# A change to a kernel

A Trainium2 kernel in raw Bass. Each change is traced through the code before it is run; then its result is given, and at the end why.

## The inputs

From the reference program:

~~~python
D_MODEL = 1024
BATCH = 1
SEQ = 256
DEPTH = 2
D_POOL = D_MODEL // 2
POOL_WINDOWS = (2, 4, 8, 16)
N_POOL_GROUPS = len(POOL_WINDOWS)
POOL_GROUP = D_POOL // N_POOL_GROUPS
D_ATTN = D_MODEL // 2
HEAD_DIM = 64
N_HEADS = D_ATTN // HEAD_DIM
DILATED_PATTERNS = ((128, 1), (512, 4), (2048, 16))
Q_BLOCK = 128
D_IN = D_POOL + 3 * D_ATTN
D_FF = 2816
N_EXPERTS = 8
TOP_K = 2
D_FF_EXPERT = 3584
EPS = 1e-6
N_DENSE = (DEPTH + 1) // 2
N_MOE = DEPTH // 2
D_MIX = D_MODEL
N_HEADS_A = 4
N_HEADS_B = 4
N_HEADS_C = D_MIX // HEAD_DIM - N_HEADS_A - N_HEADS_B
ROPE_DIM = HEAD_DIM // 4
ROPE_THETA = 500000.0
MOBA_BLOCK = 256
MOBA_TOPK = 3
DSA_TOPK = 256
IDX_HEADS = 8
IDX_DIM = 64
N_MOD = 9
RMS_EPS = 1e-6
NEG = -1e30
D_IN_2 = sum(SPLIT_SIZES)
_drawn_inputs = setup_inputs
def setup_inputs(seed=0):
    out = dict(first_inputs(seed))
    for name, value in second_inputs(seed + 1).items():
        if name != "x":
            out[name + "_2"] = value
    return out
def setup_inputs(seed=0):
    import zlib
    import numpy as np
    out = dict(_drawn_inputs(seed))
    spreads = {}
    factors = {'b_ada_2': 2.671, 'norm_g_2': 2.771, 'qk_g_2': 8.0, 'out_g_2': 4.263}
    for name, (base, spread) in spreads.items():
        noise = np.random.default_rng([zlib.crc32(name.encode()), seed]).standard_normal(out[name].shape)
        drawn = base * np.exp(spread * noise) if base else spread * noise
        out[name] = __import__('jax').numpy.asarray(drawn.astype(out[name].dtype))
    for name, factor in factors.items():
        out[name] = (out[name] * factor).astype(out[name].dtype)
    return out
~~~

## The kernel

This version passes the check below. Parts that the changes do not touch are left out, as marked.

~~~python
from contextlib import ExitStack
import concourse.bass as bass
import numpy as np
from concourse import mybir
P = 128
T = 256
D = 1024
KB = D // P
TT = T // P
D_FF = 2816
D_FFX = 3584
NE = 8
NS = 4
TILE = 3072
FB = TILE // KB // P
COLS = FB * P
HD = 64
N_MOD = 9
EPS = 1e-6
# ... lines 20 to 22 left out
MODB = N_MOD * KB
# ... lines 24 to 32 left out
ADA_PER = 2 * MODB // 4
ADA_SLOTS = 4
ADA_FFN = (0, 2, 3, 4)
MOD_BATCH = {5: 1, 6: 2, 7: 2, 8: 3, 9: 4, 10: 4}
STREAM = [IN1, OUTP, FF, IN1, OUTP, NE * FX] + [FF, IN2, OUTP, FF] * 2
STARTS = [sum(STREAM[:i]) for i in range(len(STREAM) + 1)]
N_TILES = STARTS[-1]
# ... lines 40 to 45 stand in the diff
CONST = {}
_at = 0
# ... lines 48 to 52 left out
    _at += _w
N_CONST = _at
# ... lines 55 to 64 stand in the diff
    ALU = mybir.AluOpType
    ACT = mybir.ActivationFunctionType
    AX = mybir.AxisListType.X
    ctx = ExitStack()
    with ctx:
        def sb(name, shape, dtype=fp32):
            return ctx.enter_context(nc.sbuf_tensor(name, shape, dtype))
        def sem(name):
            return ctx.enter_context(nc.semaphore(name))
        w_parts = sb("w_parts", [P, 2, 2, TILE], fp32r)
        w_hi, w_lo = w_parts[:, 0], w_parts[:, 1]
        ring = sb("ring", [P, NS, TILE])
        xT = sb("xT", [P, KB, T])
        hT = sb("hT", [P, KB, T])
        cat = hT
        a_hi = sb("a_hi", [P, KB, T], fp32r)
        a_lo = sb("a_lo", [P, KB, T], fp32r)
        sq = sb("sq", [P, KB, T])
        proj = sb("proj", [P, 21, T])
# ... lines 84 to 93 left out
        cat_sq = branch[:, 0:KB * T].rearrange("p (k t) -> p k t", k=KB)
# ... lines 95 to 98 left out
        norm_s = pT[:, 0:2, :, :].rearrange("p a k t -> p a (k t)")
# ... lines 100 to 115 left out
        wide = ctx.enter_context(nc.sbuf_tensor("wide", [P, 1], mybir.dt.int32))
        mod = sb("mod", [P, 2, MODB])
# ... lines 118 to 121 left out
        ones = sb("ones", [P, P])
        cst = sb("cst", [P, N_CONST])
        vec = sb("vec", [P, N_VEC])
# ... lines 125 to 129 left out
        def V(name, i=0, n=None):
            a, w = VEC[name]
            return vec[:, a + i:a + i + (n or 1)]
        ps = ctx.enter_context(nc.psum_tensor("ps", [P, 8, 512], fp32))
        Y = ps[:, 0:4, :].rearrange("p b (h t) -> p (b h) t", h=2)
        SS = ps[:, 6, :]
        tile_in = [sem(f"tile_in{s}") for s in range(NS)]
        tile_used = sem("tile_used")
        hi_ready = sem("hi_ready")
        split_ready = sem("split_ready")
        split_used = sem("split_used")
        ah_ready = sem("ah_ready")
        as_ready = sem("as_ready")
        ada_in = [sem(f"ada_in{s}") for s in range(ADA_SLOTS)]
# ... lines 144 to 146 left out
        loaded = sem("loaded")
        stored = sem("stored")
# ... lines 149 to 158 stand in the diff
        gu_ready = sem("gu_ready")
        sg_ready = sem("sg_ready")
        hid_ready = sem("hid_ready")
        in_ready = sem("in_ready")
        in_copied = sem("in_copied")
# ... lines 164 to 174 left out
        pt_copied = sem("pt_copied")
        o_ready = sem("o_ready")
# ... lines 177 to 183 stand in the diff
        route_exp_in = sem("route_exp_in")
        route_exp = sem("route_exp")
# ... lines 186 to 220 left out
        hid_top = sem("hid_top")
        mod_step = sem("mod_step")
# ... lines 223 to 229 stand in the diff
        root_ready = sem("root_ready")
        spread_ready = sem("spread_ready")
# ... lines 232 to 248 left out
        def after(engine, name, instruction):
            counts[name] += 1
            instruction.then_inc(chain[name], 1)
            engine.wait_ge(chain[name], counts[name])
# ... lines 253 to 257 left out
        UP = 2 * KB * P
# ... lines 259 to 264 left out
        UNITS_BEFORE = [0]
        for m in range(4):
            UNITS_BEFORE.append(UNITS_BEFORE[-1] + sum(in_units(m)))
        def up_part(c):
            return 2 * c - 1 if c else 0
# ... lines 270 to 283 left out
        def wait_unit(engine, m, u):
            i, last = unit_tile(m, u)
            if last:
# ... lines 287 to 292 stand in the diff
            for dst, src in ((vec[:, :], vectors), (xT[:, :, :], x_in), (cst[:, :], consts),
                             (wp[:, :, :], wpool), (wr[:, :, :], wrouter)):
                sp.dma_start(dst, src).then_inc(loaded, 16)
            def load(s, i):
                sp.dma_start(ring[:, s, :], wstream[i]).then_inc(tile_in[s], 16)
# ... lines 298 to 312 left out
        def _(pool):
            nc.gpsimd.memset(ones[:, :], 1.0).then_inc(const_set, 1)
# ... lines 315 to 317 left out
            pool.wait_ge(const_set, 4)
# ... lines 319 to 335 stand in the diff
                for i, step in enumerate((1, 2, 4, 8)):
                    dst = win[i % 2]
                    after(pool, "pool", nc.gpsimd.tensor_tensor(
                        dst[:, i:4, 16:16 + T], src[:, i:4, 16:16 + T],
                        src[:, i:4, 16 - step:16 - step + T], ALU.add))
                    after(pool, "pool", nc.gpsimd.tensor_scalar(
                        sq[:, i, 16:T], dst[:, i, 32:16 + T], 0.5 / step, None, ALU.mult))
                    after(pool, "pool", nc.gpsimd.tensor_tensor(
                        sq[:, i, 0:16], dst[:, i, 16:32], C("invcnt")[:, i * 16:(i + 1) * 16], ALU.mult))
                    src = dst
                nc.gpsimd.tensor_tensor(sq[:, 0:4, :], sq[:, 0:4, :], upad[:, :, 16:16 + T],
                                        ALU.subtract).then_inc(d_ready, 1)
            def softmax_units(m):
                for i in range(5):
                    if i < 4:
                        u, nk = 4 * m + i, P * (i % 2 + 1)
                        pool.wait_ge(max_ready, u + 1)
                        at = 16 * (u % 2)
                        nc.gpsimd.tensor_tensor(sm2[u % 2][:, :, 0:nk], sm2[u % 2][:, :, 0:nk],
                                                small[:, at:at + 4].unsqueeze(2).broadcast_to([P, 4, nk]),
                                                ALU.subtract).then_inc(sub_ready, 1)
                    if i > 0:
                        u, nk = 4 * m + i - 1, P * ((i - 1) % 2 + 1)
                        pool.wait_ge(rden_ready, u + 1)
                        at = 16 * (u % 2) + 8
                        nc.gpsimd.tensor_tensor(sm2[u % 2][:, :, 0:nk], sm2[u % 2][:, :, 0:nk],
                                                small[:, at:at + 4].unsqueeze(2).broadcast_to([P, 4, nk]),
                                                ALU.mult).then_inc(p_ready, 1)
            def ropes(m):
                n = len(PAIRS) * (m - 2)
                for i, (b, w) in enumerate(PAIRS):
                    pool.wait_ge(rot_ready, n + i + 1)
                    nc.gpsimd.tensor_tensor(proj[:, b:b + w, :], proj[:, b:b + w, :],
                                            C("cos").unsqueeze(1).broadcast_to([P, w, T]), ALU.mult)\
                        .then_inc(cos_ready, 1)
            def sticks(m):
                n = 8 * (m - 2)
                for h in range(9):
                    if h < 8:
                        pool.wait_ge(sp_ready, n + h + 1)
                        nc.gpsimd.tensor_tensor(st_d[:, h % 2, 2, :], st_d[:, h % 2, 0, :],
                                                C("strict"), ALU.mult).then_inc(spm_ready, 1)
                    if h > 0:
                        g = h - 1
# ... lines 380 to 421 stand in the diff
                            act.wait_ge(mod_done, MOD_BATCH[n])
                        shift = mod[:, (n - 5) // 3, 3 * ((n - 5) % 3) * KB + k:
# ... lines 424 to 429 stand in the diff
                    nc.scalar.activation(a_hi[:, k, :], src[:, k, :], ACT.Copy).then_inc(ah_ready, 1)
            def hi(stage, i, a, b):
                act.wait_ge(tile_in[(STARTS[stage] + i) % NS], 16 * ((STARTS[stage] + i) // NS + 1))
                q = SPLITS[stage] + i
                nc.scalar.activation(w_hi[:, q % 2, a:b], ring[:, (STARTS[stage] + i) % NS, a:b], ACT.Copy)\
                    .then_inc(hi_ready, 1)
            def hi_tile(stage, i):
                if i < STREAM[stage]:
                    q = SPLITS[stage] + i
                    if q >= 2:
                        act.wait_ge(split_used, q - 1)
                    for h in range(2):
                        hi(stage, i, h * TILE // 2, (h + 1) * TILE // 2)
# ... lines 443 to 445 left out
            def in_copies(m):
# ... lines 447 to 449 left out
                for b in range(feats):
                    wait_unit(act, m, b)
                    src = ps[:, u % 4, 0:T]
                    if m < 2 and b < 4:
                        dst, scale = upad[:, b, 16:16 + T], 1.0
                    else:
                        isq = (4 <= b < 8) if m < 2 else (13 <= b < 17)
                        dst, scale = proj[:, b, :], (HD ** -0.5 if isq else 1.0)
                    nc.scalar.activation(dst, src, ACT.Copy, scale=scale).then_inc(in_copied, 1)
                    u += 1
                    if b % FB == FB - 1:
# ... lines 461 to 470 stand in the diff
                    for tt in range(TT):
                        wait_unit(act, m, u - UNITS_BEFORE[m])
                        nc.scalar.activation(vtok[:, tt, at:at + w], ps[:, u % 4, 0:w], ACT.Copy)\
                            .then_inc(in_copied, 1)
# ... lines 475 to 479 left out
            def softmax_units(m, block0):
                for i in range(5):
# ... lines 482 to 486 left out
                    if i > 0:
# ... lines 488 to 497 left out
                        nc.scalar.activation(
                            cat[:, b:b + 2, tt * P:(tt + 1) * P],
                            ps[:, 4 + u % 2, 0:T].rearrange("p (b t) -> p b t", b=2), ACT.Copy)\
# ... lines 501 to 518 stand in the diff
            def mixer1(m):
# ... lines 520 to 527 left out
            def mixer2(m):
# ... lines 529 to 537 left out
                for h in range(9):
# ... lines 539 to 548 left out
                    if h > 0:
# ... lines 550 to 553 left out
                        nc.scalar.activation(st_d[:, g % 2, 3, :], st_d[:, g % 2, 1, :], ACT.Exp,
                                             scale=-1.0).then_inc(a_exp, 1)
                        if g % 2 and h >= 3:
# ... lines 557 to 574 stand in the diff
                def chunk(c, r=0, last=False):
# ... lines 576 to 610 left out
            def moe_first():
                act.wait_ge(split_used, SPLITS[MOE_STAGE])
                for n in range(2):
                    for half in range(2):
                        up_hi_half(n, 0, half)
                down_hi(0, 0)
# ... lines 617 to 671 left out
            def moe():
                act.wait_ge(wide_ready, 1)
                is_wide = nc.scalar.value_load(wide[0:1, 0:1], min_val=0, max_val=1)
                with nc.scalar.If(is_wide == 1):
# ... lines 676 to 688 stand in the diff
            for i in range(4):
                act.wait_ge(ht_ready, i + 1)
                nc.scalar.activation(htok[:, i // 2, (i % 2) * 512:(i % 2 + 1) * 512], ps[:, 4 + i % 2, :],
                                     ACT.Copy).then_inc(ht_copied, 1)
# ... lines 693 to 726 stand in the diff
                                                       ALU.mult, ALU.mult).then_inc(h_ready, 1)
                    elif n == 4:
                        nc.vector.scalar_tensor_tensor(xT[:, k, :], xT[:, k, :], V("final", k),
                                                       norm_s[:, 1, :], ALU.mult, ALU.mult)\
                            .then_inc(x_ready, 1)
                    else:
# ... lines 733 to 758 stand in the diff
                nc.vector.tensor_tensor(w_lo[:, q, a:b], ring[:, (STARTS[stage] + i) % NS, a:b],
                                        w_hi[:, q, a:b], ALU.subtract).then_inc(split_ready, 1)
                if free:
                    dve.wait_ge(split_ready, n + 1)
                    dve.sem_inc(tile_used, 1)
            def lo_tiles(stage, tiles):
# ... lines 765 to 776 stand in the diff
                        ins = nc.vector.scalar_tensor_tensor(xT[:, k, :], Y[:, k, :],
                                                             hg[:, gate, k:k + 1], xT[:, k, :],
                                                             ALU.mult, ALU.add)
                    ins.then_inc(x_ready, 1)
            def softmax_units(m, masks, mults, meanwhile=None):
                for i in range(5):
# ... lines 783 to 797 left out
                    if i > 0:
# ... lines 799 to 805 left out
                        after(dve, "dve", nc.vector.tensor_reduce(small[:, at + 4:at + 8], buf[:, :, 0:nk],
                                                                  AX, ALU.add))
                        nc.vector.reciprocal(small[:, at + 8:at + 12], small[:, at + 4:at + 8])\
# ... lines 809 to 820 stand in the diff
                    two = sq.rearrange("p (g k) t -> p g k t", g=2)
                    dve.wait_ge(csq_ready, m + 1)
                    after(dve, "dve", nc.vector.tensor_tensor(two[:, :, 0:2, :], two[:, :, 0:2, :],
# ... lines 824 to 835 stand in the diff
                    else:
                        g, root = V("out_g", (m - 2) * KB + k), Y[:, k, :]
# ... lines 838 to 844 stand in the diff
                lo(stage, j, h * TILE // 2, (h + 1) * TILE // 2, 2 * (SPLITS[stage] + j) + h, h == 1)
# ... lines 846 to 850 left out
            def mixer2(m):
# ... lines 852 to 858 stand in the diff
                    nc.vector.scalar_tensor_tensor(proj[:, b, :], proj[:, b, :],
# ... lines 860 to 990 left out
            def moe_first():
                for n in range(2):
                    for half in range(2):
                        up_lo_half(n, 0, half)
                down_lo(0, 0, xdown_first)
# ... lines 996 to 1046 left out
                def add(n_e, r, half, bank):
                    dve.wait_ge(ys_ready, r * 2 + (2 * n_e + half + 1))
                    x4 = xT[:, 4 * half:4 * half + 4, :]
                    dve.wait_ge(ys_added, r * 2 + (2 * n_e + half + 1))
                    nc.vector.tensor_tensor(x4, x4, ps[:, bank:bank + 2, :].rearrange("p b (h t) -> p (b h) t", h=2),
                                            ALU.add).then_inc(ys_added, 1)
# ... lines 1053 to 1139 left out
            def modulation(g):
# ... lines 1141 to 1144 left out
                for n in ((0,), (1, 2), (3,), (4, 5))[g]:
                    l, j = divmod(n, 3)
                    scale = mod[:, l, (3 * j + 1) * KB:(3 * j + 2) * KB]
                    nc.vector.scalar_tensor_tensor(gs[:, n, :], scale, 1.0, V("norm_g", n * KB, KB),
                                                   ALU.add, ALU.mult).then_inc(mod_step, 1)
                    nc.vector.tensor_scalar(hg[:, n, :], mod[:, l, (3 * j + 2) * KB:(3 * j + 3) * KB],
                                            1.0 if j == 1 else 0.5, None, ALU.mult).then_inc(mod_step, 1)
                if g == 0:
                    for i in range(0, 8):
                        nc.vector.tensor_scalar(qkg[:, i:i + 1], V("qk_g", i),
                                                HD ** -0.5 if i % 2 == 0 else 1.0, None, ALU.mult)\
# ... lines 1156 to 1186 stand in the diff
        def _(pe):
            mm = nc.tensor.matmul
            pe.wait_ge(loaded, 16 * 5)
            pe.wait_ge(const_set, 4)
            def mm3(o, stationary, moving, start, stop):
                mm(o, stationary[0], moving[0], start=start, stop=False, skip_group_check=True)
                mm(o, stationary[0], moving[1], start=False, stop=False, skip_group_check=True)
                return mm(o, stationary[1], moving[0], start=False, stop=stop, skip_group_check=True)
            def parts(stage, i, a, b):
                q = (SPLITS[stage] + i) % 2
                return w_hi[:, q, a:b], w_lo[:, q, a:b]
            def wait_half(stage, i, k):
                if k % (KB // 2) == 0:
                    pe.wait_ge(split_ready, 2 * (SPLITS[stage] + i) + k // (KB // 2) + 1)
# ... lines 1201 to 1226 stand in the diff
                        last = unit_tile(m, u - UNITS_BEFORE[m])[1]
                        ins.then_inc(split_used if last else in_ready, 1)
# ... lines 1229 to 1241 left out
            def outproj(m):
                stage = IN_STAGE[m] + 1
                for i in range(OUTP):
                    for b in range(min(FB, KB - i * FB)):
                        for k in range(KB):
                            if b == 0:
                                wait_half(stage, i, k)
                                if i == 0:
                                    wait_input(f"c{m}", k)
# ... lines 1251 to 1257 stand in the diff
                    pe.wait_ge(s_used, u)
                for h in range(4):
# ... lines 1260 to 1392 left out
            def ffn(f, n, norm_n):
# ... lines 1394 to 1409 stand in the diff
                    pe.wait_ge(split_ready, r * 2 + (2 * q0 + down_part(c, n) + 1))
                    for d in range(KB):
                        at = UP + d * P
# ... lines 1413 to 1418 stand in the diff
                for c in range(1, lead):
# ... lines 1420 to 1611 left out
def _proj_tiles(w):
    f = w.shape[1]
    n = -(-f // COLS)
    w = np.pad(w, ((0, 0), (0, n * COLS - f)))
# ... lines 1616 to 1626 stand in the diff
    return np.asarray(v).reshape(-1, P).T
# ... lines 1628 to 1630 left out
        at, w = CONST[name]
# ... lines 1632 to 1658 left out
    inv = np.float32(500000.0) ** (-np.arange(0, 16, 2, dtype=np.float32) / np.float32(16))
# ... lines 1660 to 1671 left out
def kernel(**inputs):
# ... lines 1673 to 1676 left out
    at = 0
    def add(tiles):
        nonlocal at
        stream[at:at + len(tiles)] = tiles
        at += len(tiles)
    for l in range(2):
        add(_proj_tiles(a["w_in"][l]))
        add(_proj_tiles(a["w_out"][l]))
        if l == 0:
# ... lines 1686 to 1692 stand in the diff
            w, np.cumsum([256, 256, 256, 256, 256, 256, 512, 64, 8, 512, 512]), axis=1)
# ... lines 1694 to 1701 left out
    cat_g = np.concatenate([np.concatenate([a["pool_scale"][l], a["attn_gain"][l]]) for l in range(2)])
# ... lines 1703 to 1709 stand in the diff
        "astream": astream,
# ... lines 1711 to 1725 left out
~~~

## The check

Each version is built for the chip and then run in the instruction-level simulator with its race detector on. The run must end, and the outputs must be finite and agree with the reference within bounds. A version can fail by a data race, a semaphore race, a deadlock, NaN or inf, wrong values, a read of memory that it has not written, or a refusal by the build. The simulator fills memory that was never written with NaN and refuses most reads of bytes that still belong to an earlier tile.

## Change 1, to the kernel above

~~~diff
--- before.py
+++ after.py
@@ -40,6 +40,8 @@
 IN_STAGE = (0, 3, 7, 11)
 FFN_STAGE = (2, 5, 6, 9, 10, 13)
 MOE_STAGE = 5
+HEADS = {0: 0, 1: 2, 2: 3, 5: 6, 6: 7, 7: 9, 8: 10, 9: 11, 10: 13}
+HEAD_AT = {n: i for i, n in enumerate(HEADS)}
 SPLITS = [STARTS[i] - (STREAM[MOE_STAGE] if i > MOE_STAGE else 0) for i in range(len(STREAM) + 1)]
 SPLIT_INPUTS = ["n0", "c0", "n1", "n2", "c1", "n5", "n6", "c2", "n7", "n8", "n9", "c3", "n10"]
 Y_STAGE = (1, 2, 4, 5, 6, 8, 9, 10, 12, 13)
@@ -55,10 +57,11 @@
 VEC = {}
 _at = 0
 for _n, _w in (("norm_mix", 2 * KB), ("norm_ffn", 2 * KB), ("final", KB), ("cat_g", 2 * KB),
-               ("norm_g", 6 * KB), ("out_g", 2 * KB), ("qk_g", 8), ("b_ada", 2 * MODB)):
+               ("norm_g", 6 * KB), ("out_g", 2 * KB), ("qk_g", 8), ("b_ada", 2 * MODB), ("eps", 1)):
     VEC[_n] = (_at, _w)
     _at += _w
 N_VEC = _at
+EPS_AT = VEC["eps"][0]
 def build(nc, x_in, wstream, astream, crow, wpool, wrouter, vectors, consts, out):
     fp32 = mybir.dt.float32
     fp32r = mybir.dt.float32r
@@ -149,10 +152,11 @@
         const_set = sem("const_set")
         x_ready = sem("x_ready")
         sq_ready = sem("sq_ready")
-        sqsum_ready = sem("sqsum_ready")
         csqsum_ready = sem("csqsum_ready")
         ss_ready = sem("ss_ready")
-        var_ready = sem("var_ready")
+        head_hi = sem("head_hi")
+        head_lo = sem("head_lo")
+        y_done = sem("y_done")
         std_ready = sem("std_ready")
         normed = sem("normed")
         h_ready = sem("h_ready")
@@ -177,7 +181,6 @@
         o_copied = sem("o_copied")
         csq_ready = sem("csq_ready")
         css_ready = sem("css_ready")
-        cvar_ready = sem("cvar_ready")
         cstd_ready = sem("cstd_ready")
         cat_ready = sem("cat_ready")
         logit_ready = sem("logit_ready")
@@ -223,7 +226,6 @@
         mod_done = sem("mod_done")
         qsq_ready = sem("qsq_ready")
         qss_ready = sem("qss_ready")
-        qvar_ready = sem("qvar_ready")
         qstd_ready = sem("qstd_ready")
         qk_ready = sem("qk_ready")
         rot_ready = sem("rot_ready")
@@ -287,6 +289,19 @@
                 engine.wait_ge(split_used, i + 1)
             else:
                 engine.wait_ge(in_ready, not_last[m, u])
+        def head_part(n, half):
+            wide = UP if HEADS[n] in FFN_STAGE else TILE
+            return slice(half * wide // 2, (half + 1) * wide // 2)
+        Y_COUNT = {}
+        done = 0
+        for stage in Y_STAGE:
+            if stage == MOE_STAGE:
+                continue
+            for k in range(KB):
+                last = k == KB - 1 or (stage not in FFN_STAGE and k % FB == FB - 1)
+                done += not last
+                Y_COUNT[stage, k] = (last, SPLITS[stage + 1] if stage in FFN_STAGE
+                                     else SPLITS[stage] + k // FB + 1) if last else (last, done)
         block = ctx.enter_context(nc.Block())
         @block.sync
         def _(sp):
@@ -319,17 +334,25 @@
             pool.wait_ge(loaded, 16 * 5)
             def row():
                 pool.dma_start(silu_row, crow).then_inc(crow_in, 16)
-            def ada_stream(g, more):
+            def ada_stream(g):
                 at = g * ADA_PER
                 for i in range(ADA_SLOTS):
                     if at:
                         pool.wait_ge(ada_used, at)
                     pool.dma_start(ada_w[:, i, :], astream[at + i]).then_inc(ada_in[i], 16)
-                with nc.gpsimd.Fori(1, more * ADA_PER // ADA_SLOTS) as r:
+                with nc.gpsimd.Fori(1, ADA_PER // ADA_SLOTS) as r:
                     for i in range(ADA_SLOTS):
                         pool.wait_ge(ada_used, r * ADA_SLOTS + (at + i - ADA_SLOTS + 1))
                         pool.dma_start(ada_w[:, i, :], astream[bass.ds(r * ADA_SLOTS + (at + i), 1), :, :]
                                        .rearrange("a p n -> p (a n)")).then_inc(ada_in[i], 16)
+            def head(n):
+                stage = HEADS[n]
+                s, q = STARTS[stage] % NS, SPLITS[stage] % 2
+                for half in range(2):
+                    at = head_part(n, half)
+                    pool.wait_ge(head_hi, 2 * HEAD_AT[n] + half + 1)
+                    nc.gpsimd.tensor_tensor(w_lo[:, q, at], ring[:, s, at], w_hi[:, q, at], ALU.subtract)\
+                        .then_inc(head_lo, 1)
             def windows(m):
                 pool.wait_ge(in_copied, UNITS_BEFORE[m] + 4)
                 src = upad
@@ -380,42 +403,61 @@
                         pool.wait_ge(a_exp, n + g + 1)
                         nc.gpsimd.tensor_tensor(st_d[:, g % 2, 3, :], st_d[:, g % 2, 3, :],
                                                 C("strict"), ALU.mult).then_inc(a_ready, 1)
-            for m in range(2):
-                windows(m)
-                softmax_units(m)
-                if m == 0:
-                    pool.wait_ge(as_ready, KB * (SPLIT_INPUTS.index("c0") + 1))
-                    row()
-                    ada_stream(0, 1)
+            head(0)
+            windows(0)
+            softmax_units(0)
+            head(1)
+            row()
+            ada_stream(0)
+            head(2)
+            windows(1)
+            softmax_units(1)
             pool.wait_ge(x_ready, KB * 4)
             row()
-            ada_stream(1, 1)
-            for m in range(2, 4):
-                ropes(m)
-                sticks(m)
-                softmax_units(m)
-                if m == 2:
-                    pool.wait_ge(as_ready, KB * (SPLIT_INPUTS.index("c2") + 1))
-                    row()
-                    ada_stream(2, 2)
+            head(5)
+            ada_stream(1)
+            head(6)
+            ropes(2)
+            sticks(2)
+            softmax_units(2)
+            head(7)
+            row()
+            ada_stream(2)
+            head(8)
+            ada_stream(3)
+            head(9)
+            ropes(3)
+            sticks(3)
+            softmax_units(3)
+            head(10)
         @block.scalar
         def _(act):
             act.wait_ge(loaded, 16 * 5)
             act.wait_ge(const_set, 4)
-            def norm(n, meanwhile=None):
-                for i in range(4):
+            def head(n, half):
+                stage, at = HEADS[n], head_part(n, half)
+                q = SPLITS[stage]
+                act.wait_ge(tile_in[STARTS[stage] % NS], 16 * (STARTS[stage] // NS + 1))
+                if q >= 2:
+                    act.wait_ge(split_used, q - 1)
+                nc.scalar.activation(w_hi[:, q % 2, at], ring[:, STARTS[stage] % NS, at], ACT.Copy)\
+                    .then_inc(head_hi, 1)
+            def norm(n):
+                if n in HEADS:
+                    head(n, 0)
+                for k in range(KB):
                     if n:
-                        act.wait_ge(x_ready, KB * (n - 1) + 2 * i + 2)
-                    nc.scalar.activation(sq[:, 2 * i:2 * i + 2, :], xT[:, 2 * i:2 * i + 2, :],
-                                         ACT.Square).then_inc(sq_ready, 1)
-                if meanwhile:
-                    meanwhile()
-                act.wait_ge(var_ready, n + 1)
-                nc.scalar.activation(norm_s[:, 0, :], norm_s[:, 0, :], ACT.Sqrt).then_inc(std_ready, 1)
-                if n < 5:
-                    if n < 3:
-                        split_input(f"n{n}", hT, h_ready, KB * n)
-                else:
+                        act.wait_ge(x_ready, KB * (n - 1) + k + 1)
+                    nc.scalar.activation(sq[:, k, :], xT[:, k, :], ACT.Square, scale=D ** -0.5)\
+                        .then_inc(sq_ready, 1)
+                act.wait_ge(ss_ready, n + 1)
+                nc.scalar.activation(norm_s[:, 0, :], SS[:, 0:T], ACT.Sqrt, bias=V("eps")).then_inc(std_ready, 1)
+                if n in HEADS:
+                    head(n, 1)
+                    act.sem_inc(hi_ready, 1 if HEADS[n] in FFN_STAGE else 2)
+                if n < 3:
+                    split_input(f"n{n}", hT, h_ready, KB * n)
+                elif n >= 5:
                     for k in range(KB):
                         act.wait_ge(normed, KB * (n - 5) + k + 1)
                         if k == 0:
@@ -424,6 +466,13 @@
                                     3 * ((n - 5) % 3) * KB + k + 1]
                         nc.scalar.activation(a_hi[:, k, :], sq[:, k, :], ACT.Identity, bias=shift)\
                             .then_inc(ah_ready, 1)
+                if n in HEADS:
+                    stage = HEADS[n]
+                    if stage in FFN_STAGE:
+                        act.wait_ge(split_used, SPLITS[stage])
+                        hi(stage, 1, 0, UP)
+                    else:
+                        hi_tile(stage, 1)
             def split_input(name, src, ready, before):
                 for k in range(KB):
                     act.wait_ge(ready, before + k + 1)
@@ -461,10 +510,11 @@
                         hi_tile(stage, b // FB + 2)
                     if m >= 2 and b == 8:
                         act.wait_ge(in_copied, UNITS_BEFORE[m] + 8)
-                        nc.scalar.activation(sq[:, :, :], proj[:, 0:8, :], ACT.Square).then_inc(qsq_ready, 1)
+                        nc.scalar.activation(sq[:, :, :], proj[:, 0:8, :], ACT.Square, scale=HD ** -0.5)\
+                            .then_inc(qsq_ready, 1)
                     if m >= 2 and b == 17:
-                        act.wait_ge(qvar_ready, m - 1)
-                        nc.scalar.activation(norm_s[0:16, 0, :], norm_s[0:16, 0, :], ACT.Sqrt)\
+                        act.wait_ge(qss_ready, m - 1)
+                        nc.scalar.activation(norm_s[0:16, 0, :], SS[0:16, 0:T], ACT.Sqrt, bias=vec[0:16, EPS_AT:EPS_AT + 1])\
                             .then_inc(qstd_ready, 1)
                 at = 0
                 for w in (IN1_V if m < 2 else IN2_V):
@@ -501,18 +551,19 @@
                             .then_inc(o_copied, 1)
                         if m >= 2 and tt == 1:
                             act.wait_ge(o_copied, u + 1)
-                            nc.scalar.activation(cat_sq[:, b:b + 2, :], cat[:, b:b + 2, :], ACT.Square)\
+                            nc.scalar.activation(cat_sq[:, b:b + 2, :], cat[:, b:b + 2, :], ACT.Square, scale=HD ** -0.5)\
                                 .then_inc(csq_ready, 1)
             def cat_norm(m):
                 if m < 2:
                     act.wait_ge(o_copied, 4 * (m + 1))
                     act.wait_ge(z_copied, 2 * (m + 1))
                     nc.scalar.activation(sq[:, :, :], cat[:, :, :], ACT.Square).then_inc(csq_ready, 1)
-                act.wait_ge(cvar_ready, m + 1)
+                act.wait_ge(css_ready, m + 1)
                 if m < 2:
-                    nc.scalar.activation(sq[:, 0:2, :], sq[:, 0:2, :], ACT.Sqrt).then_inc(cstd_ready, 1)
+                    nc.scalar.activation(sq[:, 0:2, :], SS.rearrange("p (b t) -> p b t", b=2), ACT.Sqrt,
+                                         scale=1.0 / 512, bias=V("eps")).then_inc(cstd_ready, 1)
                 else:
-                    nc.scalar.activation(norm_s[0:16, 0, :], norm_s[0:16, 0, :], ACT.Sqrt)\
+                    nc.scalar.activation(norm_s[0:16, 0, :], SS[0:16, 0:T], ACT.Sqrt, bias=vec[0:16, EPS_AT:EPS_AT + 1])\
                         .then_inc(cstd_ready, 1)
                 split_input(f"c{m}", cat, cat_ready, KB * m)
                 hi_outproj(IN_STAGE[m] + 1)
@@ -557,18 +608,14 @@
                             copy_sticks(m, (h - 1) // 2 - 1)
                 copy_sticks(m, 3)
                 act.wait_ge(co_copied, 4 * (m - 1))
-                nc.scalar.activation(cat_sq[:, 4:8, :], cat[:, 4:8, :], ACT.Square).then_inc(csq_ready, 1)
+                nc.scalar.activation(cat_sq[:, 4:8, :], cat[:, 4:8, :], ACT.Square, scale=HD ** -0.5)\
+                    .then_inc(csq_ready, 1)
                 softmax_units(m, 0)
                 cat_norm(m)
             def copy_sticks(m, pair):
                 act.wait_ge(co_ready, 8 * (m - 2) + 2 * pair + 2)
                 nc.scalar.activation(cat[:, 4 + pair, :], ps[:, 4 + pair % 2, 0:T], ACT.Copy)\
                     .then_inc(co_copied, 1)
-            def hi_first(f):
-                stage = FFN_STAGE[f]
-                for c in range(2):
-                    act.wait_ge(split_used, SPLITS[stage] + c - 1)
-                    hi(stage, c, 0, UP)
             def ffn(f, n):
                 base, stage = chunks_before(f), FFN_STAGE[f]
                 q0, i0 = SPLITS[stage], STARTS[stage]
@@ -676,13 +723,11 @@
                     moe_wide()
                 with nc.scalar.Else():
                     moe_fast()
-            def tiles_first(stage):
-                return lambda: [hi_tile(stage, i) for i in range(2)]
-            norm(0, tiles_first(0))
+            norm(0)
             mixer1(0)
-            norm(1, lambda: hi_first(0))
+            norm(1)
             ffn(0, FF)
-            norm(2, tiles_first(IN_STAGE[1]))
+            norm(2)
             mixer1(1)
             norm(3)
             moe_first()
@@ -693,34 +738,27 @@
             act.wait_ge(route_exp_in, 1)
             nc.scalar.activation(rt[:, 8, :, 0:1], rt[:, 7, :, 0:1], ACT.Exp).then_inc(route_exp, 1)
             moe()
-            norm(4, lambda: hi_first(2))
+            norm(4)
             for l in range(2):
-                norm(5 + 3 * l, (lambda: hi_first(4)) if l else None)
+                norm(5 + 3 * l)
                 ffn(2 + 2 * l, FF)
-                norm(6 + 3 * l, tiles_first(IN_STAGE[2 + l]))
+                norm(6 + 3 * l)
                 mixer2(2 + l)
-                norm(7 + 3 * l, lambda: hi_first(3 + 2 * l))
+                norm(7 + 3 * l)
                 ffn(3 + 2 * l, FF)
         @block.vector
         def _(dve):
             dve.wait_ge(loaded, 16 * 5)
             dve.wait_ge(const_set, 4)
-            def mean_eps(dst, src, inv, signal):
-                nc.vector.tensor_scalar(dst, src, inv, EPS, ALU.mult, ALU.add).then_inc(signal, 1)
-            def norm(n, meanwhile=None, later=None):
-                for i in range(1, 4):
-                    dve.wait_ge(sq_ready, 4 * n + i + 1)
-                    after(dve, "dve", nc.vector.tensor_tensor(sq[:, 0:2, :], sq[:, 0:2, :],
-                                                              sq[:, 2 * i:2 * i + 2, :], ALU.add))
-                nc.vector.tensor_tensor(sq[:, 0, :], sq[:, 0, :], sq[:, 1, :], ALU.add)\
-                    .then_inc(sqsum_ready, 1)
-                if meanwhile:
-                    meanwhile()
-                dve.wait_ge(ss_ready, n + 1)
-                mean_eps(norm_s[:, 0, :], SS[:, 0:T], 1.0 / D, var_ready)
+            def norm(n):
+                if n >= 5:
+                    s_at = lambda k: 3 * ((n - 5) % 3) * KB + k
+                    e = SPLIT_INPUTS.index(f"n{n}")
+                elif n < 3:
+                    e = SPLIT_INPUTS.index(f"n{n}")
                 dve.wait_ge(std_ready, n + 1)
                 after(dve, "dve", nc.vector.reciprocal(norm_s[:, 1, :], norm_s[:, 0, :]))
-                for k in range(KB):
+                def scaled(k):
                     if n < 4:
                         g = V("norm_ffn" if n % 2 else "norm_mix", (n // 2) * KB + k)
                         nc.vector.scalar_tensor_tensor(hT[:, k, :], xT[:, k, :], g, norm_s[:, 1, :],
@@ -733,26 +771,44 @@
                         nc.vector.scalar_tensor_tensor(sq[:, k, :], xT[:, k, :],
                                                        gs[:, n - 5, k:k + 1], norm_s[:, 1, :],
                                                        ALU.mult, ALU.mult).then_inc(normed, 1)
-                if n not in (3, 4):
-                    split_input(f"n{n}", hT if n < 3 else sq)
-                if later:
-                    later()
-            def split_input(name, src):
-                e = SPLIT_INPUTS.index(name)
-                n = int(name[1:])
+                def rest(k):
+                    dve.wait_ge(ah_ready, KB * e + k + 1)
+                    if n >= 5:
+                        dve.wait_ge(normed, KB * (n - 5) + k + 1)
+                        at = s_at(k)
+                        nc.vector.scalar_tensor_tensor(
+                            a_lo[:, k, :], sq[:, k, :], mod[:, (n - 5) // 3, at:at + 1], a_hi[:, k, :],
+                            ALU.add, ALU.subtract).then_inc(as_ready, 1)
+                    else:
+                        dve.wait_ge(h_ready, KB * n + k + 1)
+                        nc.vector.tensor_tensor(a_lo[:, k, :], hT[:, k, :], a_hi[:, k, :],
+                                                ALU.subtract).then_inc(as_ready, 1)
+                if n in (3, 4):
+                    for k in range(KB):
+                        scaled(k)
+                else:
+                    scaled(0)
+                    for k in range(1, KB):
+                        scaled(k)
+                        rest(k - 1)
+                    rest(KB - 1)
+                if n in HEADS:
+                    stage = HEADS[n]
+                    dve.wait_ge(head_lo, 2 * HEAD_AT[n] + 2)
+                    if stage in FFN_STAGE:
+                        dve.sem_inc(split_ready, 1)
+                        lo(stage, 1, 0, UP, 2 * SPLITS[stage] + 1, False)
+                    else:
+                        dve.sem_inc(split_ready, 2)
+                        dve.sem_inc(tile_used, 1)
+                        lo_tiles(stage, [1])
+            def split_cat(m):
+                e = SPLIT_INPUTS.index(f"c{m}")
                 for k in range(KB):
                     dve.wait_ge(ah_ready, KB * e + k + 1)
-                    if name[0] == "n" and n >= 5:
-                        dve.wait_ge(normed, KB * (n - 5) + k + 1)
-                        at = 3 * ((n - 5) % 3) * KB + k
-                        ins = nc.vector.scalar_tensor_tensor(
-                            a_lo[:, k, :], src[:, k, :], mod[:, (n - 5) // 3, at:at + 1], a_hi[:, k, :],
-                            ALU.add, ALU.subtract)
-                    else:
-                        dve.wait_ge(h_ready if name[0] == "n" else cat_ready, KB * n + k + 1)
-                        ins = nc.vector.tensor_tensor(a_lo[:, k, :], src[:, k, :], a_hi[:, k, :],
-                                                      ALU.subtract)
-                    ins.then_inc(as_ready, 1)
+                    dve.wait_ge(cat_ready, KB * m + k + 1)
+                    nc.vector.tensor_tensor(a_lo[:, k, :], cat[:, k, :], a_hi[:, k, :],
+                                            ALU.subtract).then_inc(as_ready, 1)
             def lo(stage, i, a, b, n, free):
                 dve.wait_ge(hi_ready, n + 1)
                 q = (SPLITS[stage] + i) % 2
@@ -765,12 +821,10 @@
                 for i in tiles:
                     for h in range(2):
                         lo(stage, i, h * TILE // 2, (h + 1) * TILE // 2, 2 * (SPLITS[stage] + i) + h, h == 1)
-            def lo_first(f, c):
-                stage = FFN_STAGE[f]
-                lo(stage, c, 0, UP, 2 * SPLITS[stage] + up_part(c), False)
             def residual(r, gate=None):
-                dve.wait_ge(split_used, SPLITS[Y_STAGE[r] + 1])
                 for k in range(KB):
+                    last, count = Y_COUNT[Y_STAGE[r], k | 1]
+                    dve.wait_ge(split_used if last else y_done, count)
                     if gate is None:
                         ins = nc.vector.tensor_tensor(xT[:, k, :], xT[:, k, :], Y[:, k, :], ALU.add)
                     else:
@@ -809,12 +863,8 @@
                             .then_inc(rden_ready, 1)
                         if meanwhile and i < 4:
                             meanwhile(i)
-            def head_roots(sums_ready, n, var_ready_, std_ready_, meanwhile=None):
-                dve.wait_ge(sums_ready, n)
-                mean_eps(norm_s[0:16, 0, :], SS[0:16, 0:T], 1.0 / HD, var_ready_)
-                if meanwhile:
-                    meanwhile()
-                dve.wait_ge(std_ready_, n)
+            def head_roots(rooted, n):
+                dve.wait_ge(rooted, n)
                 nc.vector.reciprocal(norm_s[0:16, 1, :], norm_s[0:16, 0, :]).then_inc(root_ready, 1)
             def cat_norm(m):
                 if m < 2:
@@ -824,12 +874,10 @@
                                                               two[:, :, 2:4, :], ALU.add))
                     nc.vector.tensor_tensor(two[:, :, 0, :], two[:, :, 0, :], two[:, :, 1, :], ALU.add)\
                         .then_inc(csqsum_ready, 1)
-                    dve.wait_ge(css_ready, m + 1)
-                    mean_eps(sq[:, 0:2, :], SS.rearrange("p (b t) -> p b t", b=2), 1.0 / 512, cvar_ready)
                     dve.wait_ge(cstd_ready, m + 1)
                     after(dve, "dve", nc.vector.reciprocal(sq[:, 0:2, :], sq[:, 0:2, :]))
                 else:
-                    head_roots(css_ready, m + 1, cvar_ready, cstd_ready)
+                    head_roots(cstd_ready, m + 1)
                 for k in range(KB):
                     if m < 2:
                         g, root = V("cat_g", m * KB + k), sq[:, k // 4, :]
@@ -838,7 +886,7 @@
                         dve.wait_ge(spread_ready, KB // 2 * (2 * (m - 2) + 1) + k // 2 + 1)
                     nc.vector.scalar_tensor_tensor(cat[:, k, :], cat[:, k, :], g, root,
                                                    ALU.mult, ALU.mult).then_inc(cat_ready, 1)
-                split_input(f"c{m}", cat)
+                split_cat(m)
                 lo_tiles(IN_STAGE[m] + 1, range(2, OUTP))
             def lo_outproj(m, j, h):
                 stage = IN_STAGE[m] + 1
@@ -852,7 +900,8 @@
                 l = m - 2
                 tiles = STREAM[IN_STAGE[m]]
                 lo_tiles(IN_STAGE[m], range(2, 7))
-                head_roots(qss_ready, l + 1, qvar_ready, qstd_ready, lambda: lo_tiles(IN_STAGE[m], [7]))
+                lo_tiles(IN_STAGE[m], [7])
+                head_roots(qstd_ready, l + 1)
                 lo_tiles(IN_STAGE[m], range(8, tiles))
                 for b in range(8):
                     dve.wait_ge(spread_ready, KB * l + b // 2 + 1)
@@ -1156,31 +1205,28 @@
                             .then_inc(mod_step, 1)
                 dve.wait_ge(mod_step, 8 + 2 * (1, 3, 4, 6)[g])
                 dve.sem_inc(mod_done, 1)
-            def tiles_first(stage):
-                return [lambda i=i: lo_tiles(stage, [i]) for i in range(2)]
-            def chunks_first(f):
-                return [lambda c=c: lo_first(f, c) for c in range(2)]
-            norm(0, *tiles_first(0))
+            norm(0)
             mixer1(0)
             residual(0)
-            norm(1, *chunks_first(0))
+            norm(1)
             ffn(0, FF)
             residual(1)
-            norm(2, *tiles_first(IN_STAGE[1]))
+            norm(2)
             mixer1(1)
             residual(2)
-            norm(3, later=moe_first)
+            norm(3)
+            moe_first()
             router()
             moe()
-            norm(4, *chunks_first(2))
+            norm(4)
             for l in range(2):
-                norm(5 + 3 * l, *(chunks_first(4) if l else ()))
+                norm(5 + 3 * l)
                 ffn(2 + 2 * l, FF)
                 residual(4 + 3 * l, 3 * l)
-                norm(6 + 3 * l, *tiles_first(IN_STAGE[2 + l]))
+                norm(6 + 3 * l)
                 mixer2(2 + l)
                 residual(5 + 3 * l, 3 * l + 1)
-                norm(7 + 3 * l, *chunks_first(3 + 2 * l))
+                norm(7 + 3 * l)
                 ffn(3 + 2 * l, FF)
                 residual(6 + 3 * l, 3 * l + 2)
         @block.tensor
@@ -1201,26 +1247,41 @@
             def wait_input(name, k):
                 pe.wait_ge(as_ready, KB * SPLIT_INPUTS.index(name) + k + 1)
             def norm(n):
-                pe.wait_ge(sqsum_ready, n + 1)
-                mm(SS[:, 0:T], ones[:, :], sq[:, 0, :], start=True, stop=True).then_inc(ss_ready, 1)
+                for k in range(KB):
+                    pe.wait_ge(sq_ready, KB * n + k + 1)
+                    ins = mm(SS[:, 0:T], ones[:, :], sq[:, k, :], start=k == 0, stop=k == KB - 1)
+                ins.then_inc(ss_ready, 1)
+            def wait_head(n, k):
+                if k % (KB // 2) == 0:
+                    pe.wait_ge(head_lo, 2 * HEAD_AT[n] + k // (KB // 2) + 1)
+                wait_input(f"n{n}", k)
             def wait_h(n, k):
                 pe.wait_ge(h_ready, KB * n + k + 1)
             def inproj(m, n):
                 u = UNITS_BEFORE[m]
                 stage = IN_STAGE[m]
                 feats = IN1_F if m < 2 else IN2_F
-                for i in range(feats):
+                for b in range(FB):
+                    if u + b >= 4:
+                        pe.wait_ge(in_copied, u + b - 3)
+                for k in range(KB):
+                    wait_head(n, k)
+                    for b in range(FB):
+                        at = k * COLS + b * P
+                        ins = mm3(ps[:, (u + b) % 4, 0:T], parts(stage, 0, at, at + P),
+                                  (a_hi[:, k, :], a_lo[:, k, :]), k == 0, k == KB - 1)
+                        if k == KB - 1:
+                            ins.then_inc(split_used if b == FB - 1 else in_ready, 1)
+                u += FB
+                for i in range(1, feats):
                     if m >= 2 and i == 5:
                         pe.wait_ge(qsq_ready, m - 1)
                         head_sums(qss_ready, sq, range(KB))
                     for b in range(FB):
-                        if u >= 4:
-                            pe.wait_ge(in_copied, u - 3)
+                        pe.wait_ge(in_copied, max(u - 3, 1))
                         for k in range(KB):
                             if b == 0:
                                 wait_half(stage, i, k)
-                                if i == 0:
-                                    wait_input(f"n{n}", k)
                             at = k * COLS + b * P
                             ins = mm3(ps[:, u % 4, 0:T], parts(stage, i, at, at + P),
                                       (a_hi[:, k, :], a_lo[:, k, :]), k == 0, k == KB - 1)
@@ -1251,7 +1312,7 @@
                             at = k * COLS + b * P
                             ins = mm3(Y[:, i * FB + b, :], parts(stage, i, at, at + P),
                                       (a_hi[:, k, :], a_lo[:, k, :]), k == 0, k == KB - 1)
-                    ins.then_inc(split_used, 1)
+                        ins.then_inc(split_used if Y_COUNT[stage, i * FB + b][0] else y_done, 1)
             def scores(u, tt, qb, kb):
                 nk = P * (tt + 1)
                 if u:
@@ -1394,16 +1455,17 @@
                 base, stage = chunks_before(f), FFN_STAGE[f]
                 q0 = SPLITS[stage]
                 def up(c, r=0):
-                    pe.wait_ge(split_ready, r * 2 + (2 * q0 + up_part(c) + 1))
+                    if c:
+                        pe.wait_ge(split_ready, r * 2 + (2 * q0 + up_part(c) + 1))
                     if base + c >= 2:
                         pe.wait_ge(hid_ready, r + (base + c - 1))
-                    for g in range(2):
-                        for k in range(KB):
-                            if c == 0 and g == 0:
-                                wait_input(f"n{norm_n}", k)
-                            at = (g * KB + k) * P
-                            ins = mm3(ps[:, 4 + c % 2, g * T:(g + 1) * T], parts(stage, c, at, at + P),
-                                      (a_hi[:, k, :], a_lo[:, k, :]), k == 0, k == KB - 1)
+                    for k, g in [(k, g) for k in range(KB) for g in range(2)] if c == 0 else \
+                            [(k, g) for g in range(2) for k in range(KB)]:
+                        if c == 0 and g == 0:
+                            wait_head(norm_n, k)
+                        at = (2 * k + g) * P
+                        ins = mm3(ps[:, 4 + c % 2, g * T:(g + 1) * T], parts(stage, c, at, at + P),
+                                  (a_hi[:, k, :], a_lo[:, k, :]), k == 0 and (c > 0 or g == 0), k == KB - 1)
                     ins.then_inc(gu_ready, 1)
                 def down(c, r=0):
                     pe.wait_ge(hid_ready, r + (base + c + 1))
@@ -1413,6 +1475,8 @@
                         ins = mm3(Y[:, d, :], parts(stage, c, at, at + P),
                                   (hid_hi[:, c % 2, :], hid_lo[:, c % 2, :]),
                                   c == 0 and d % 2 == 0, c == n - 1)
+                        if c == n - 1 and d < KB - 1:
+                            ins.then_inc(y_done, 1)
                     ins.then_inc(split_used, 1)
                 lead, rounds = ffn_loop(n)
                 up(0)
@@ -1616,11 +1680,6 @@
     return w.reshape(KB, P, n, COLS).transpose(2, 1, 0, 3).reshape(n, P, TILE)
 def _ffn_tiles(wg, wu, wd):
     n = wg.shape[1] // P
-    g = wg.reshape(KB, P, n, P).transpose(2, 1, 0, 3).reshape(n, P, D)
-    u = wu.reshape(KB, P, n, P).transpose(2, 1, 0, 3).reshape(n, P, D)
-    return np.concatenate([g, u, wd.reshape(n, P, D)], axis=2)
-def _moe_tiles(wg, wu, wd):
-    n = wg.shape[1] // P
     gu = np.stack([w.reshape(KB, P, n, P).transpose(2, 1, 0, 3) for w in (wg, wu)], axis=3)
     return np.concatenate([gu.reshape(n, P, 2 * D), wd.reshape(n, P, D)], axis=2)
 def _col(v):
@@ -1686,7 +1745,7 @@
             add(_ffn_tiles(a["ffn_wg"][0], a["ffn_wu"][0], a["ffn_wd"][0]))
         else:
             for e in range(NE):
-                add(_moe_tiles(a["moe_wg"][0, e], a["moe_wu"][0, e], a["moe_wd"][0, e]))
+                add(_ffn_tiles(a["moe_wg"][0, e], a["moe_wu"][0, e], a["moe_wd"][0, e]))
     for l in range(2):
         w = a["w_in_2"][l]
         qa, ka, va, qb, kb, vb, qi, ki, wi, qc, kc, vc = np.split(
@@ -1703,7 +1762,7 @@
     qk = np.concatenate([np.tile(a["qk_g_2"], (1, 1, 2)).reshape(-1)])
     vectors = np.concatenate([_col(v) for v in (
         a["norm_mix"], a["norm_ffn"], a["final_norm"], cat_g, a["norm_g_2"], a["out_g_2"], qk,
-        a["b_ada_2"])], axis=1)
+        a["b_ada_2"], np.full(P, EPS, np.float32))], axis=1)
     host = {
         "x_in": a["x"][0].T.reshape(KB, P, T).transpose(1, 0, 2),
         "wstream": stream,
~~~

### Trace

1. Hunks in order.
- `HEADS`, `HEAD_AT`; new `"eps"` column of `vec`, `EPS_AT`.
- Semaphores: `sqsum_ready`, `var_ready`, `cvar_ready`, `qvar_ready` go; `head_hi`, `head_lo`, `y_done` come.
- `head_part`, `Y_COUNT`.
- Pool: `ada_stream(g)` loses `more`; `head(n)` writes `w_lo`; new call order.
- ScalarE: `head` writes `w_hi`; per-k Square into `sq`; Sqrt reads `SS` (bank 6) with bias; scales on the q and cat squares; `hi_first` goes.
- VectorE: `mean_eps` goes; `norm` interleaves `scaled` and `rest`; `split_cat`; `residual` waits per k; `head_roots`.
- TensorE: 8-matmul `norm`; k-outer first tile of `inproj`; `y_done` in `outproj` and `down`; `up` interleaved.
- Host: one FFN layout, eps column.

2. Constants. TILE = 3072, FB = 3072/8/128 = 3, COLS = 384, UP = 2048. OUTP covers KB = 8 blocks in 3 tiles. The eps column arrives with the `vec` DMA, and ScalarE waits on `loaded` ≥ 80 first. `_col` of 128 values gives [128, 1]. `vec` is written before any bias read.

3. Operand legality. Pool `head` touches only SBUF: `w_lo`, `ring`, `w_hi`. Its output is fp32r; the Trainium skill does not say whether GpSimd may write float32r, so a build refusal stays a possibility only. Sqrt takes a PSUM input with an SBUF pointer bias, which the Trainium skill page "ScalarE activation tables: per-element evaluation and per-set limits" allows. The 16-partition forms pair `SS[0:16]` with `vec[0:16]`.

4. Counts of `hi_ready` and `split_ready`. Take n = 0, stage 0. ScalarE adds 2 to `hi_ready`, then `hi_tile(0, 1)` brings 3 and 4. VectorE waits `head_lo` ≥ 2, adds 2 to `split_ready`, and `lo_tiles(0, [1])` waits for 3 and 4. For an FFN stage with q0 = SPLITS: one added, then `hi(stage, 1, 0, UP)` gives 2q0+2, and `lo(..., 2 * SPLITS[stage] + 1, False)` waits n+1 = 2q0+2. This equals the old `up_part(1)` = 1. Norm 4 formerly did stage 6; norm 5 now does, with `HEADS[5]` = 6. The counts agree.

5. May the bare `act.sem_inc(hi_ready, ...)` release a reader early? It carries no completion of the `head(n, 1)` copy just before it. The first consumer waits for 2q+3, or 2q0+2 in an FFN, which needs the attached increment of a later copy. VectorE's two `sem_inc` follow `dve.wait_ge(head_lo, 2 * HEAD_AT[n] + 2)`, so the ring slot is freed only after pool has read both halves. Closed.

6. Overwrite of `w_hi` and `w_lo`. `head` waits `split_used` ≥ q−1, so tile q−2 is consumed; pool follows through `head_hi`. Halves match the PE's `wait_head`: half of TILE is 1536 = 4·384, and half of UP is 1024 = (2·4+0)·128. k = 0 and k = 4 wait for 2·HEAD_AT+1 and +2.

7. `up(0)` in one bank. The first matmul (k=0, g=0) has start set; g=1 at k=0 has none. The Trainium skill page "PSUM — Partial Sum Buffer" states that the first start clears the bits of the whole bank, so g=1 finds clear bits on columns 256:512 and overwrites. The values hold. For c > 0, g=1 starts after g=0 has ended. The host layout `(2 * k + g) * P` matches the stacked tiles; the ScalarE and VectorE chunk bodies are left out.

8. `Y_COUNT` for stage 1. k=0,1 give `y_done` 1,2; k=2 is last with SPLITS+1; k=3,4 give 3,4; k=5 is last; k=6 gives 5; k=7 is last with SPLITS+3. `residual` waits on `k | 1`: k=0,1 wait for 2, k=2,3 for 3, k=4,5 for SPLITS+2, k=6,7 for SPLITS+3. Each pair shares a bank, and matmuls finish in program order, so both halves are complete before the read. FFN stage 2 gives 6 to 12 and `down` increments 7 times. Did `c == n - 1` fall inside the hardware loop? `ffn_loop` is left out.

9. First tile of `inproj`. It uses three banks (u+b)%4, each started at k=0, after `in_copied` ≥ u+b−3. For m=0, u=3 waits `max(0, 1)` = 1. Completion follows b = 0, 1, 2, the same increments as before.

10. `sq` in the new norm. ScalarE writes `sq[:, k, :]`; the PE reads it after `sq_ready` ≥ 8n+k+1. `scaled` rewrites `sq` for n ≥ 5 after `std_ready`, which follows `ss_ready`, attached to the last matmul. Norm 5 follows norm 4: its squares wait on `x_ready`, raised after `std_ready` 5, so earlier reads are done. `SS` is rewritten by norm 5 after that same chain. The scales give sum/D and sum/HD as before.

11. Is the new Sqrt in `cat_norm` (m < 2) safe? It writes `sq[:, 0:2, :]` after `css_ready`, so after the PE read of the sums, and after VectorE's adds through `csqsum_ready`. Closed.

12. The q-norm Sqrt at `b == 17` now waits only on `qss_ready` and writes `norm_s[0:16, 0, :]`. `norm_s` aliases `pT`. The last reader was norm 6's reciprocal, which precedes `normed`, on which ScalarE waited. The bank 6 read collides with nothing printed: later spread matmuls, and what the PE issues after them, follow `root_ready`, which follows `qstd_ready`. `head_sums` and the spread are left out.

13. Removed pool waits. `pool.wait_ge(as_ready, ... "c0")` guarded `row()` and `ada_stream(0)`, whose `silu_row` and `ada_w` definitions are left out. `head(1)` now stands there. It waits on `head_hi` 3, 4; 3 is issued after `split_input("c0")` and `hi_outproj`; 4 follows `ss_ready` ≥ 2, which follows `residual(0)` and so all of `split_cat(0)`. The order is stronger than before. `head(7)` covers c2 the same way.

14. Deadlock from the pool order? `ada_stream(0)` blocks on `ada_used` until it is consumed during ffn(0), then `head(2)` runs. `head(5)` needs ScalarE's `head(5, 1)`, which precedes its `mod_done` wait of batch 1, streamed earlier. `row()` before `head(5)` is unchanged in place. `ada_stream(1)` starts after `head(5)`, and is consumed in ffn(2) per `ADA_FFN` = (0, 2, 3, 4). The old stream could start only after norm 4 and now starts slightly later. `ada_stream(2)` belongs to ffn(3), then `head(8)`, then `ada_stream(3)`, which waits `ada_used` ≥ 108 and is consumed in ffn(4). Norm 8 needs batch 3 only, norm 9 batch 4. No cycle among the printed lines.

15. ScalarE after norm: `act.wait_ge(split_used, SPLITS[stage])` needs the previous stage finished, which `residual` k=7 already required. In VectorE, `rest(k - 1)` waits on `ah_ready`, which needs nothing of VectorE past `scaled(k - 1)`, issued earlier. `a_lo` and `a_hi` writes follow `std_ready`, after all `x_ready`, after the last matmul of the previous stage.

16. Early `residual`. It reads banks 0 to 2 while the PE still writes later banks, which differ. It writes `xT[:, k, :]`, last read in the previous norm. Squares into `sq` for norm 1 may start while outproj runs; outproj reads only `a_hi`, `a_lo` and weights, and `cat_norm`'s `sq` reads precede `x_ready` through `cat_ready` waits in `split_cat`. For FFN stages, whether hidden buffers alias `sq` is left out; VectorE's chunk work precedes `residual`, but the last `down` reads `hid_hi` and `hid_lo` while Squares start, so an alias there cannot be excluded or shown.

17. Weighing. No printed line gives a certain fault. Possible ones rest on unseen lines: an alias under the early Squares, and the fp32r write on pool. The riskiest new access is the early read of `Y`, closed by `Y_COUNT[Y_STAGE[r], k | 1]`. The forecast is a pass, with a data race the next most likely outcome.

Verdict before the run: it passes the check (chance of passing: 57 in 100).

### Result

The version passed the check. It also gave the right result on a Trainium2 chip.

## Why change 1 passed

A near version failed with a data race:

~~~text
PsumBankConflict: PSUM bank conflict (core 0): DVE READ(ps) and the earlier PE WRITE(ps) both use PSUM bank 1, partitions 0-31, and nothing orders them: the earlier instruction is PE instruction #558 and engine DVE is only synchronized with PE instructions through #534.
Prior Instruction I-9313 :  PE Matmult out=[dt.float32@ps_set+768:[[4096, 128], [1, 256]]] in=[dt.float32r@a_hi_set+1792:[[2048, 128], [1, 256]], dt.float32r@w_parts_set+11904:[[12288, 128], [1, 128]]] start_tensor_calc=False stop_tensor_calc=True tile_size=(128, 128) tile_position=(0, 0)  update:S[y_done]++1
[cut]
~~~

From that version to this one:

~~~diff
--- before.py
+++ after.py
@@ -824,5 +824,5 @@
             def residual(r, gate=None):
                 for k in range(KB):
-                    last, count = Y_COUNT[Y_STAGE[r], k]
+                    last, count = Y_COUNT[Y_STAGE[r], k | 1]
                     dve.wait_ge(split_used if last else y_done, count)
                     if gate is None:
~~~

The tightest place is the new early `residual`, which reads `Y` while the PE still writes later blocks. From the code, `Y = ps[:, 0:4, :].rearrange("p b (h t) -> p (b h) t", h=2)` puts blocks 2j and 2j+1 in bank j. The Trainium skill page "PSUM — Partial Sum Buffer" gives the rule: two engines on one bank and quadrant at once collide even on disjoint columns, so the guard goes by bank. `Y_COUNT[Y_STAGE[r], k | 1]` makes each read wait for the odd block, the later writer of that bank.

The near version waits on `Y_COUNT[Y_STAGE[r], k]`. In stage 1, k=2 then waits only for `split_used` at block 2, the end of tile 0. The message names a PE write at `ps_set+768`, column 256 of bank 1, which is block 3. It reads `a_hi_set+1792`, k = 7, and increments `y_done`. The gap of 558 − 534 = 24 equals 8 × 3 matmuls, one block of `outproj`. The DVE read is cut from the message; it is likely `Y[:, 2, :]` in `residual(0)`. The near version on a chip: not run. Before the change, one wait on `SPLITS[Y_STAGE[r] + 1]` covered all eight blocks.

The trace in hindsight. The forecast was right. Step 8 decided it, pairing blocks by bank under `k | 1`; its counts recount correctly.

Step 14 is false in "The old stream could start only after norm 4". The old `ada_stream(1, 1)` stood behind `pool.wait_ge(x_ready, KB * 4)`. That count, 32, is the one the last Square of norm 4 itself waits for, and norm 4 raises `x_ready` from 33 to 40 only afterwards. The slip does not touch the verdict.

Steps 7, 8, 12, 13, 14 and 16 rested partly on left-out lines. The result settles the open doubts: the build accepted pool's fp32r write, `down` raised `y_done` as counted, and the race detector reported no race under the early Squares.

To carry over. When one wait for a whole matmul stage is replaced by per-block waits on PSUM output, map the blocks to banks and check that each read waits for the last write into its bank, not only for its own columns.
